# A change to a kernel

A Trainium2 kernel in raw Bass. Each change is traced through the code before it is run; then its result is given, and at the end why.

## The inputs

From the reference program:

~~~python
D_MODEL = 1024
BATCH = 1
SEQ = 256
DEPTH = 2
GRID_W = 64
CTX_LEN = 256
N_EVEN = (DEPTH + 1) // 2
N_ODD = DEPTH // 2
MLSTM_HEADS = 4
MLSTM_DQK = 64
MLSTM_DV = 128
MLSTM_CHUNK = 64
HGRN_HEADS = 4
HGRN_DK = 128
HGRN_DV = 128
HGRN_CHUNK = 32
HYENA_WIDTH = 512
HYENA_GROUPS = 8
HYENA_ORDER = 2
HYENA_EMB = 33
HYENA_FILTER_HIDDEN = 64
HYENA_SHORT = 3
HYENA_TARGET = 1e-2
HYENA_FAST_PCT = 0.3
HYENA_SLOW_PCT = 1.5
RET_HEADS = 4
RET_DQK = 128
RET_DV = 128
RET_CHUNK = 64
ROPE_BASE = 10000.0
N_EXPERTS = 64
TOP_K = 8
EXPERT_HIDDEN = 256
SHARED_HIDDEN = 256
ROUTED_SCALE = 2.5
MOE_BLOCK = 128
DEEPNORM_ALPHA = (2 * DEPTH) ** 0.25
DEEPNORM_BETA = (8 * DEPTH) ** -0.25
EPS = 1e-5
NEG_BIG = -1e30
MLSTM_SPLITS = (MLSTM_HEADS * MLSTM_DQK, MLSTM_HEADS * MLSTM_DQK, MLSTM_HEADS * MLSTM_DV, MLSTM_HEADS * MLSTM_DV, 4 * MLSTM_HEADS)
HGRN_SPLITS = (HGRN_HEADS * HGRN_DK, HGRN_HEADS * HGRN_DV, HGRN_HEADS * HGRN_DK, HGRN_HEADS * HGRN_DK, HGRN_HEADS * HGRN_DV)
~~~

The reference program's inputs, by name, type and shape:

~~~text
x: float32 [1, 256, 1024]
c: float32 [1, 1024]
ctx: float32 [1, 256, 1024]
c_ctx: float32 [1024]
ada_w: float32 [2, 1024, 6144]
ada_b: float32 [2, 6144]
ln_w: float32 [2, 2, 1024]
ln_b: float32 [2, 2, 1024]
even_w_in: float32 [1, 1024, 4112]
mlstm_gate_b: float32 [1, 4, 4]
mlstm_norm_w: float32 [1, 512]
hgrn_lb: float32 [1, 512]
hgrn_norm_w: float32 [1, 512]
even_w_out: float32 [1, 1024, 1024]
odd_w_in: float32 [1, 1024, 3584]
hy_conv_w: float32 [1, 3, 1536]
hy_conv_b: float32 [1, 1536]
hy_f_w1: float32 [1, 33, 64]
hy_f_b1: float32 [1, 64]
hy_f_w2: float32 [1, 64, 64]
hy_f_b2: float32 [1, 64]
hy_f_w3: float32 [1, 64, 64]
hy_f_b3: float32 [1, 64]
hy_f_freq: float32 [1, 64]
hy_f_wout: float32 [1, 64, 2048]
hy_skip: float32 [1, 2, 512]
hy_norm_w: float32 [1, 512]
ret_log_decay: float32 [1, 2, 4]
ret_norm_w: float32 [1, 512]
odd_w_out: float32 [1, 1024, 1024]
router_w: float32 [2, 1024, 64]
router_bias: float32 [2, 64]
exp_w1: float32 [2, 64, 1024, 256]
exp_w3: float32 [2, 64, 1024, 256]
exp_w2: float32 [2, 64, 256, 1024]
sh_w1: float32 [2, 1024, 256]
sh_w3: float32 [2, 1024, 256]
sh_w2: float32 [2, 256, 1024]
~~~

## The kernel

This version passes the check below. Parts that the changes do not touch are left out, as marked.

~~~python
import math
from contextlib import ExitStack
import numpy as np
import concourse.bass as bass
from concourse import mybir
P = 128
D = 1024
KT = D // P
T = 512
NT = T // P
CTX = 256
LAT = 256
TW = 512
HEADS = 4
CHUNK = 32
NCH = T // CHUNK
# ... lines 17 to 50 left out
def shape_tables():
# ... lines 52 to 55 left out
    same = (i[:, None] // CHUNK) == (i[None, :] // CHUNK)
    chunk_of = (i[:, None] // CHUNK == np.arange(P // CHUNK)[None, :]).astype(np.float32)
    iota = np.broadcast_to(np.arange(P, dtype=np.float32), (P, P))
# ... lines 59 to 61 left out
    base = np.concatenate([ident, upper, lower, upper * same, lower * same, chunk_of, iota,
# ... lines 63 to 109 left out
def new_sem(g, name):
    g.n_sems += 1
    sem = g.nc.alloc_semaphore(f"{name}_{g.n_sems}")
    g.sems.append(sem)
    return sem
# ... lines 115 to 133 left out
def load_stage(g):
# ... lines 135 to 139 left out
    with nc.Block() as block:
        @block.sync
        def _(sp):
            for dst, src in loads:
                sp.dma_start(dst, src).then_inc(loaded, 16)
        @block.gpsimd
        def _(pool):
            pool.memset(g.zero_row[:], 0.0).then_inc(zeroed, 1)
            pool.memset(g.ada_rows[:], 0.0).then_inc(zeroed, 1)
            pool.wait_ge(zeroed, 2)
        @block.scalar
        def _(act):
            act.wait_ge(loaded, 16 * len(loads))
            nc.scalar.activation(g.c_act[:], g.c_cols[:], ACT.Silu).then_inc(act_done, 1)
            act.wait_ge(act_done, 1)
class AdaRows:
    PIECES, PER_GROUP = 12, 4
# ... lines 157 to 161 left out
    def load_piece(self, eng, n):
        if n >= self.slots:
            eng.wait_ge(self.used, n - self.slots + 1)
        src = self.g.dram["ada_w"][self.l, n // self.PER_GROUP, n % self.PER_GROUP]
        eng.dma_start(self.ring[:, n % self.slots], src).then_inc(self.loaded[n % self.slots], 16)
# ... lines 167 to 171 left out
        bank = self.g.bank[self.banks[group % 2]]
# ... lines 173 to 204 left out
            def _(sp):
                rows.load(sp)
            @block.tensor
            def _(pe):
                for n in range(rows.PIECES):
                    rows.multiply(pe, n)
            @block.scalar
            def _(act):
                for group in range(3):
                    rows.copy(act, group)
def ada_columns_stage(g, l):
    nc = g.nc
    bias_loaded, turned, added = (new_sem(g, n) for n in ("ada_b_loaded", "ada_turned", "ada_added"))
    with ExitStack() as ctx:
        bias = ctx.enter_context(nc.sbuf_tensor(f"ada_bias{l}", [P, MODS * KT], F32))
        with nc.Block() as block:
            @block.sync
            def _(sp):
                sp.dma_start(bias[:], g.dram["ada_b"][l]).then_inc(bias_loaded, 16)
            @block.tensor
            def _(pe):
                for group in range(3):
                    for c in range(4):
                        last = nc.tensor.transpose(g.bank[group][:, c * P:(c + 1) * P], g.ada_rows[:, group, c * P:(c + 1) * P], g.ident)
                    last.then_inc(turned, 1)
            @block.vector
            def _(dve):
                link = Chain(dve, added)
                dve.wait_ge(bias_loaded, 16)
                mods = g.mods[:, l]
                for group in range(3):
                    dve.wait_ge(turned, group + 1)
                    part = slice(group * 16, group * 16 + 16)
                    src = g.bank[group][:].rearrange("p (c j x) -> p j c x", c=4, x=32)[:, :, :, 0:2]
                    link(nc.vector.tensor_tensor(mods[:, part].rearrange("p (j c) v -> p j c v", j=4), src,
                                                 bias[:, part].rearrange("p (j c) -> p j c", j=4).unsqueeze(3).broadcast_to([P, 4, 4, 2]), ALU.add))
# ... lines 241 to 243 left out
def modulate_stage(g, l, shift, scale, tiles, rows, prefetch):
# ... lines 245 to 247 left out
    turned, modulated, row_ready, row_copied = (new_sem(g, x) for x in ("turned", "modulated", "row_ready", "row_copied"))
    mods = g.mods[:, l]
    with nc.Block() as block:
        @block.sync
        def _(sp):
            prefetch.start(sp)
        @block.tensor
        def _(pe):
            for k in range(KT):
                if k >= 4:
                    pe.wait_ge(modulated, len(streams) * (k - 3))
                for i in tiles:
                    last = nc.tensor.transpose(g.bank[k % 4][:, i * P:(i + 1) * P], g.h[:, i, k * P:(k + 1) * P], g.ident)
                last.then_inc(turned, 1)
            for v in range(2):
                for k in range(KT):
                    col = mods[:, rows * KT + k, v:v + 1].broadcast_to([P, P])
                    last = nc.tensor.matmul(g.bank[4 + 2 * v + k // 4][:, (k % 4) * P:(k % 4 + 1) * P], col, g.ident,
                                            start=True, stop=True)
            last.then_inc(row_ready, 1)
        @block.scalar
        def _(act):
            for k in range(KT):
                act.wait_ge(turned, k + 1)
                for v, a, b in streams:
                    nc.scalar.activation(g.xt[:, k, a:b], g.bank[k % 4][:, a:b], ACT.Identity,
                                         bias=mods[:, shift * KT + k, v:v + 1],
                                         scale=mods[:, scale * KT + k, v:v + 1]).then_inc(modulated, 1)
        @block.vector
        def _(dve):
            dve.wait_ge(row_ready, 1)
            for v in range(2):
                for half in range(2):
                    nc.vector.tensor_copy(g.mod_row[:, v, half * 512:(half + 1) * 512],
                                          g.bank[4 + 2 * v + half][:]).then_inc(row_copied, 1)
# ... lines 283 to 294 left out
        for _ in self.groups[:self.SLOTS]:
            self.load(eng)
def projection_stage(g, weights, jobs, side=None, prefetched=None):
# ... lines 298 to 300 left out
    for gi, (_, kind, tiles, dst, fn) in enumerate(jobs):
        for j in (range(4) if kind == "T" else range(len(tiles))):
            outs.append((gi, kind, tiles, j, dst, fn))
    last_of = {gi: n for n, (gi, *_) in enumerate(outs)}
# ... lines 305 to 309 left out
    silus = [n for n, o in enumerate(outs) if o[-1] == "silu"]
    with ExitStack() as ctx:
# ... lines 312 to 315 left out
        BANKS = 6 if side else 8
        if side:
            side.emptied = emptied
        with nc.Block() as block:
            @block.sync
            def _(sp):
                for gi in range(w_in.next, len(jobs)):
                    if gi >= SLOTS:
                        sp.wait_ge(produced, last_of[gi - SLOTS] + 1)
                    w_in.load(sp)
                if side:
                    side.sync(sp)
            if side:
                @block.gpsimd
                def _(pool):
                    side.load(pool)
            @block.tensor
            def _(pe):
                for n, (gi, kind, tiles, j, dst, fn) in enumerate(outs):
# ... lines 335 to 352 left out
            def _(act):
                for n, (gi, kind, tiles, j, dst, fn) in enumerate(outs):
# ... lines 355 to 357 left out
                    src = g.bank[n % BANKS][:, 0:wd]
                    if fn == "sigmoid":
                        act.wait_ge(produced, n + 1)
                        nc.scalar.activation(dst(j), src, ACT.Sigmoid).then_inc(act_evac, 1)
                    elif fn == "silu":
# ... lines 363 to 366 left out
                        nc.scalar.activation(sig[:, m % 2, 0:wd], src, ACT.Sigmoid).then_inc(squashed, 1)
            @block.vector
            def _(dve):
                for n, (gi, kind, tiles, j, dst, fn) in enumerate(outs):
# ... lines 371 to 373 left out
                    src = g.bank[n % BANKS][:, 0:wd]
                    if fn == "sigmoid":
                        continue
                    if fn == "silu":
                        m = silus.index(n)
                        dve.wait_ge(squashed, m + 1)
                        nc.vector.tensor_tensor(dst(j), src, sig[:, m % 2, 0:wd], ALU.mult).then_inc(dve_evac, 1)
                        continue
                    dve.wait_ge(produced, n + 1)
                    if fn == "heads":
                        src = src.rearrange("p (h d) -> p h d", h=HEADS)
                    if fn == "q_scale" and j < 2:
                        nc.vector.tensor_scalar(dst(j), src, 64.0 ** -0.5, None, ALU.mult).then_inc(dve_evac, 1)
                    else:
                        nc.vector.tensor_copy(dst(j), src).then_inc(dve_evac, 1)
# ... lines 389 to 396 left out
def gates_stage(g, s):
    nc = g.nc
    loaded, made, activated, step, turned = (new_sem(g, x) for x in ("gate_w_loaded", "gates_made", "gate_act", "gate_step", "gate_turned"))
    act_step, moved = new_sem(g, "gate_act_step"), new_sem(g, "gates_moved")
    with ExitStack() as ctx:
# ... lines 402 to 404 left out
        with nc.Block() as block:
            @block.sync
            def _(sp):
                sp.dma_start(wg[:], g.dram["w_gates"]).then_inc(loaded, 16)
                sp.dma_start(gb[:], g.dram["gate_b"]).then_inc(loaded, 16)
            @block.tensor
            def _(pe):
# ... lines 412 to 418 left out
                for d in range(2):
                    for c, src in enumerate((tmp["a"], tmp["m"])):
                        for i in range(NT):
                            at = ((d * 2 + c) * NT + i) * HEADS
                            last = nc.tensor.transpose(g.bank[4][:, at:at + HEADS], src[:, d, i * P:(i + 1) * P],
                                                       g.ident[0:HEADS, 0:HEADS])
                last.then_inc(turned, 1)
            @block.scalar
            def _(act):
                act.wait_ge(made, 1)
                for q in range(4):
                    nc.scalar.activation(tmp["x" if q % 2 else "a"][:, q // 2], g.bank[0][32 * q:32 * q + HEADS, :], ACT.Copy).then_inc(moved, 1)
                act.wait_ge(step, s["n_abs"])
                nc.scalar.activation(tmp["e"][:], tmp["e"][:], ACT.Exp, scale=-1.0).then_inc(act_step, 1)
                act.wait_ge(act_step, 1)
                nc.scalar.activation(tmp["e"][:], tmp["e"][:], ACT.Ln, bias=1.0).then_inc(activated, 1)
                act.wait_ge(turned, 1)
                cols = g.bank[4][:, 0:2 * 2 * NT * HEADS].rearrange("p (d c i) -> p d c i", d=2, c=2)
                nc.scalar.activation(s["a_col"][:], cols[:, :, 0, :], ACT.Copy).then_inc(activated, 1)
                nc.scalar.activation(s["floor_col"][:], cols[:, :, 1, :], ACT.Exp, scale=-1.0).then_inc(activated, 1)
# ... lines 439 to 462 left out
def mlstm_stage(g, s):
    nc = g.nc
    scored, row_max_ready, clamped, exped, weighted, read, summed, step = (
        new_sem(g, x) for x in ("scores_ready", "max_rows_ready", "clamped", "exp_ready", "weights_ready",
                                "scores_used", "values_summed", "dve_step"))
    pool_masked = new_sem(g, "diag_masked")
    units = [(h, d) for h in range(HEADS) for d in range(2)]
    pieces = [(u, j, n, rng) for u, (h, d) in enumerate(units) for j in range(NT)
              for n, rng in enumerate(mlstm_tiles(d, j))]
    tri = {0: g.upper, 1: g.lower}
    with ExitStack() as ctx:
# ... lines 474 to 477 left out
        S = g.bank[0:4]
        ndone = {u: sum(1 for p in pieces if p[0] <= u) for u in range(len(units))}
        ndone[-1] = 0
        with nc.Block() as block:
            @block.sync
            def _(sp):
                sp.dma_start(negsel[:], g.dram["t_negsel"].rearrange("h (a b) -> h a b", a=HEADS)).then_inc(loaded, 16)
            @block.tensor
            def _(pe):
                pe.wait_ge(loaded, 16)
                def scores(u):
# ... lines 489 to 492 left out
                    if d == 0:
                        if u >= 1:
                            pe.wait_ge(weighted, ndone[u - 1])
                        r = slice(64 * (h % 2), 64 * (h % 2) + 64)
                        for j in range(NT):
                            nc.tensor.matmul(S[j][:], s["kT"][r, h // 2, j * P:(j + 1) * P], s["qT"][r, h // 2, :],
                                             start=True, stop=True).then_inc(scored, 1)
# ... lines 500 to 518 left out
            def _(act):
                for n, (u, j, k, (a, b)) in enumerate(pieces):
                    act.wait_ge(clamped, n + 1)
                    w = e[:, u % 2, j, a * P:b * P]
                    nc.scalar.activation(w, w, ACT.Exp).then_inc(exped, 1)
            @block.vector
            def _(dve):
# ... lines 526 to 537 left out
                def weigh(u):
                    h, d = units[u]
                    for n, (uu, j, k, (a, b)) in enumerate(pieces):
# ... lines 541 to 544 left out
                        if k == 0:
                            if d == 0:
                                dve.wait_ge(scored, h * NT + j + 1)
                            link(nc.vector.tensor_tensor(w, w, tri[d], ALU.mult))
                        nc.vector.tensor_tensor(w, w, S[j][:, a * P:b * P], ALU.mult).then_inc(weighted, 1)
                def finish(u):
# ... lines 551 to 561 left out
                    for i in range(NT):
                        src = g.bank[6 + i // 2][:, (i % 2) * 256:(i % 2) * 256 + P]
                        dst = s["y"][:, i, h * P:(h + 1) * P]
                        if d == 0:
                            ins = nc.vector.tensor_scalar(dst, src, inv[:, i:i + 1], None, ALU.mult)
                        else:
                            ins = nc.vector.scalar_tensor_tensor(dst, src, inv[:, i:i + 1], dst, ALU.mult, ALU.add)
# ... lines 569 to 579 left out
def norm_stage(g, y, tiles, groups, center, gate, w_name, mix_base, tag, prefetch=None):
# ... lines 581 to 583 left out
    loaded, step, rooted, turned, copied = (new_sem(g, x) for x in ("norm_w_loaded", "norm_step", "norm_root", "mix_turned", "mix_copied"))
    with ExitStack() as ctx:
# ... lines 586 to 591 left out
        with nc.Block() as block:
            @block.sync
            def _(sp):
                sp.dma_start(w[:], g.dram[w_name]).then_inc(loaded, 16)
                if prefetch:
                    prefetch.start(sp)
            @block.vector
            def _(dve):
                link = Chain(dve, step)
                if center:
                    link(nc.vector.tensor_reduce(st[:, 0], flat, AX.X, ALU.add))
                    link(nc.vector.tensor_scalar(st[:, 0], st[:, 0], 1.0 / width, None, ALU.mult))
                    link(nc.vector.tensor_tensor(flat, flat, st[:, 0].unsqueeze(3).broadcast_to([P, nt, groups, width]), ALU.subtract))
# ... lines 605 to 610 left out
                link(nc.vector.tensor_tensor(flat, flat, st[:, 1].unsqueeze(3).broadcast_to([P, nt, groups, width]), ALU.mult))
                dve.wait_ge(loaded, 16)
                link(nc.vector.tensor_tensor(y, y, w[:].unsqueeze(1).broadcast_to([P, nt, 512]), ALU.mult))
                if gate is not None:
                    link(nc.vector.tensor_tensor(y, y, gate, ALU.mult))
                marks["gated"] = link.n
            @block.scalar
            def _(act):
                act.wait_ge(step, marks["var"])
                nc.scalar.activation(st[:, 1], st[:, 1], ACT.Sqrt).then_inc(rooted, 1)
                for c in range(4):
                    act.wait_ge(turned, c + 1)
                    nc.scalar.activation(g.mix[:, mix_base + c, tiles[0] * P:(tiles[-1] + 1) * P],
                                         g.bank[c][:, 0:nt * P], ACT.Copy).then_inc(copied, 1)
            @block.tensor
            def _(pe):
                pe.wait_ge(step, marks["gated"])
                for c in range(4):
                    for n in range(nt):
                        last = nc.tensor.transpose(g.bank[c][:, n * P:(n + 1) * P], y[:, n, c * P:(c + 1) * P], g.ident)
                    last.then_inc(turned, 1)
def hgrn_stage(g, work, s):
    nc = g.nc
    TILE_CH = P // CHUNK
    SR = 2 * TILE_CH + 1
    (lb_loaded, prep, act_prep, vmasked, zeroed, turned, k1_ready, scored, masked, located, stated, out_ready,
     added) = (new_sem(g, x) for x in (
        "lb_loaded", "hgrn_prep", "hgrn_act", "v_masked", "sc_zeroed", "k1_turned", "k1_ready", "hgrn_scored",
        "hgrn_masked", "s_loc_ready", "state_ready", "hgrn_out_ready", "hgrn_added"))
    lb_step = new_sem(g, "lb_step")
    lb_act = new_sem(g, "lb_act")
    with ExitStack() as ctx:
        sb = lambda n, shape: ctx.enter_context(nc.sbuf_tensor(f"hgrn_{n}", shape, F32))
        lbw = sb("lb", [P, 4, HEADS])
        k, A = (sb(n, [P, HEADS * T]) for n in ("k", "A"))
# ... lines 646 to 652 stand in the diff
        st_more = E.rearrange("p (h s v) -> p h s v", h=HEADS, v=P)
        def state(h, chunk):
            slot = chunk % SR
            return st[:, h, slot] if slot <= TILE_CH else st_more[:, h, slot - TILE_CH - 1]
        def per_chunk(x):
            return x.rearrange("p (c t) -> p c t", t=CHUNK)
        with nc.Block() as block:
            @block.sync
            def _(sp):
                sp.dma_start(lbw[:, 0], g.dram["lb_cols"]).then_inc(lb_loaded, 16)
            @block.scalar
            def _(act):
                act.wait_ge(lb_step, 1)
                nc.scalar.activation(lbw[:, 1], lbw[:, 1], ACT.Exp).then_inc(lb_act, 1)
            @block.vector
            def _(dve):
                link = Chain(dve, lb_step)
                dve.wait_ge(lb_loaded, 16)
                link(nc.vector.tensor_tensor(lbw[:, 1], lbw[:, 0], lbw[:, 0], ALU.subtract))
                dve.wait_ge(lb_act, 1)
                link(nc.vector.reciprocal(lbw[:, 2], lbw[:, 1]))
                link(nc.vector.tensor_tensor(lbw[:, 1], lbw[:, 1], lbw[:, 2], ALU.mult))
                link(nc.vector.tensor_tensor(lbw[:, 2], lbw[:, 1], lbw[:, 1], ALU.subtract))
                link(nc.vector.tensor_scalar(lbw[:, 3], lbw[:, 2], -1.0, 1.0, ALU.mult, ALU.add))
            @block.gpsimd
            def _(pool):
                pool.memset(reset[:], 1.0).then_inc(zeroed, 1)
                pool.wait_ge(zeroed, 1)
                pool.memset(per_chunk(reset[:])[:, :, 0:1], 0.0).then_inc(zeroed, 1)
                pool.memset(sc[:], 0.0).then_inc(zeroed, 1)
                pool.wait_ge(zeroed, 3)
        for d in range(2):
            f = s["f"][d]
            Q2 = f.rearrange("p h t -> p (h t)")
            rev = slice(None, None, -1) if d else slice(None)
            last_t, mid_t = (CHUNK - 1, CHUNK // 2 - 1) if d == 0 else (0, CHUNK // 2)
            tiles = [0, 1, 2, 3] if d == 0 else [1, 0, 3, 2]
            chunk_order = list(range(TILE_CH)) if d == 0 else list(range(TILE_CH))[::-1]
            marks = {}
            ff = f.rearrange("p h t -> p (h t)")
            halves = [slice(0, 2 * T), slice(2 * T, 4 * T)]
            def chunks(half):
                Ac = per_chunk(A[:, half])
                shape = [P, 2 * NCH, CHUNK]
                return Ac, Ac[:, :, mid_t:mid_t + 1].broadcast_to(shape), Ac[:, :, last_t:last_t + 1].broadcast_to(shape)
            prep, act_prep = new_sem(g, "hgrn_prep"), new_sem(g, "hgrn_act")
            with nc.Block() as block:
                @block.vector
                def _(dve):
# ... lines 702 to 709 left out
                    for n, half in enumerate(halves):
                        dve.wait_ge(act_prep, n + 1)
                        for at in range(half.start, half.stop, T):
                            own = slice(at, at + T)
                            link(nc.vector.tensor_tensor_scan(A[:, own][:, rev], reset[:], E[:, own][:, rev], 0.0, ALU.mult, ALU.add))
                        marks["A", half.start] = link.n
                        Ac, mid, end = chunks(half)
                        link(nc.vector.tensor_tensor(per_chunk(D1[:, half]), Ac, mid, ALU.subtract))
                    for n, half in enumerate(halves):
                        dve.wait_ge(act_prep, 4 + 2 * n)
                        link(nc.vector.tensor_tensor(Q1[:, half], E[:, half], q[:, half], ALU.mult))
                        marks["Q1", half.start] = link.n
                    for n, half in enumerate(halves):
                        Ac, mid, end = chunks(half)
                        link(nc.vector.tensor_tensor(per_chunk(K1[:, half]), end, Ac, ALU.subtract))
                        marks["K1", half.start] = link.n
                    for n, half in enumerate(halves):
                        dve.wait_ge(act_prep, 7 + 2 * n)
                        link(nc.vector.tensor_tensor(Q2[:, half], E[:, half], q[:, half], ALU.mult))
                    for n, half in enumerate(halves):
                        dve.wait_ge(act_prep, 10)
                        link(nc.vector.tensor_tensor(D1[:, half], D1[:, half], k[:, half], ALU.mult))
                    for n, half in enumerate(halves):
                        dve.wait_ge(act_prep, 11 + n)
                        link(nc.vector.tensor_tensor(K1[:, half], K1[:, half], k[:, half], ALU.mult))
                @block.scalar
                def _(act):
                    for half in halves:
                        act.wait_ge(prep, marks["floor", half.start])
                        nc.scalar.activation(E[:, half], ff[:, half], ACT.Ln).then_inc(act_prep, 1)
                    for half in halves:
                        act.wait_ge(prep, marks["A", half.start])
                        ends = per_chunk(A[:, half])[:, :, last_t]
                        nc.scalar.activation(dend[:, half.start // CHUNK:half.stop // CHUNK], ends, ACT.Exp).then_inc(act_prep, 1)
                        nc.scalar.activation(E[:, half], A[:, half], ACT.Exp).then_inc(act_prep, 1)
                    for n, half in enumerate(halves):
                        act.wait_ge(prep, marks["Q1", half.start])
                        nc.scalar.activation(E[:, half], D1[:, half], ACT.Exp).then_inc(act_prep, 1)
                        act.wait_ge(act_prep, 7 + 2 * n)
                        nc.scalar.activation(D1[:, half], D1[:, half], ACT.Exp, scale=-1.0).then_inc(act_prep, 1)
# ... lines 750 to 757 stand in the diff
            with nc.Block() as block:
                @block.tensor
                def _(pe):
                    def turn_keys(n):
                        i = tiles[n]
                        if n >= 1:
                            pe.wait_ge(k1_ready, n)
                        for h in range(HEADS):
                            at = h * T + i * P
                            last = nc.tensor.transpose(g.bank[0][:, h * P:(h + 1) * P], K1[:, at:at + P], g.ident)
                        last.then_inc(turned, 1)
                        if n >= 1:
                            pe.wait_ge(masked, n * HEADS)
                        for h in range(HEADS):
                            at = h * T + i * P
                            last = nc.tensor.matmul(g.bank[1][:, h * P:(h + 1) * P], D1[:, at:at + P], Q2[:, at:at + P],
# ... lines 774 to 785 stand in the diff
                        if n + 1 < len(tiles):
                            turn_keys(n + 1)
                            locate(n + 1)
                        if n >= 2:
                            pe.wait_ge(added, n - 1)
                        for h in range(HEADS):
                            pe.wait_ge(masked, n * HEADS + h + 1)
                            out = g.bank[6 + n % 2][:, h * P:(h + 1) * P]
                            nc.tensor.matmul(out, sc[:, d, n % 2, h], s["v"][:, i, h * P:(h + 1) * P], start=True, stop=False, skip_group_check=True)
                            for m, c in enumerate(chunk_order):
                                pe.wait_ge(stated, HEADS * (n * TILE_CH + m)) if n or m else pe.wait_ge(state_zeroed, 1)
                                at = h * T + i * P + c * CHUNK
                                last = nc.tensor.matmul(out[c * CHUNK:(c + 1) * CHUNK, :], Q1[:, at:at + CHUNK], state(h, n * TILE_CH + m),
                                                        start=False, stop=m == TILE_CH - 1, skip_group_check=True)
                        last.then_inc(out_ready, 1)
                @block.scalar
                def _(act):
# ... lines 803 to 820 stand in the diff
                    dve.wait_ge(state_zeroed, 1)
                    def add(n):
                        i = tiles[n]
                        dve.wait_ge(out_ready, n + 1)
                        src = g.bank[6 + n % 2][:]
                        if d == 0:
                            nc.vector.tensor_copy(s["y"][:, i], src).then_inc(added, 1)
                        else:
                            nc.vector.tensor_tensor(s["y"][:, i], s["y"][:, i], src, ALU.add).then_inc(added, 1)
                    for n, i in enumerate(tiles):
                        dve.wait_ge(scored, n + 1)
                        for h in range(HEADS):
                            nc.vector.copy_predicated(sc[:, d, n % 2, h], keep.bitcast(U32), g.bank[1][:, h * P:(h + 1) * P]).then_inc(masked, 1)
                        for m, c in enumerate(chunk_order):
# ... lines 835 to 846 stand in the diff
def residual_stage(g, l, which, tiles, w_out):
    nc = g.nc
    (ln_loaded, produced, step, rooted) = (new_sem(g, x) for x in ("ln_loaded", "y_produced", "ln_step", "ln_root"))
    tag = f"{l}{which}"
    with ExitStack() as ctx:
        ln = ctx.enter_context(nc.sbuf_tensor(f"ln{tag}", [P, 2, D], F32))
        z = ctx.enter_context(nc.sbuf_tensor(f"ln_z{tag}", [P, 2, D], F32))
        stats = ctx.enter_context(nc.sbuf_tensor(f"ln_stats{tag}", [P, 2, 2, 6], F32))
        mv = ctx.enter_context(nc.sbuf_tensor(f"ln_mv{tag}", [P, 4, 4], F32))
        marks = {}
        w = w_out.tile
        with nc.Block() as block:
            @block.sync
            def _(sp):
                sp.dma_start(ln[:], g.dram["ln_rows"][l, which]).then_inc(ln_loaded, 16)
            @block.tensor
            def _(pe):
                pe.wait_ge(w_out.loaded, 16)
                for n, i in enumerate(tiles):
                    for half in range(2):
                        u = 2 * n + half
                        for k in range(KT):
                            last = nc.tensor.matmul(g.bank[u % 8][:], g.mix[:, k, i * P:(i + 1) * P], w[:, k, half * 512:(half + 1) * 512],
                                                    start=k == 0, stop=k == KT - 1)
                        last.then_inc(produced, 1)
            @block.vector
            def _(dve):
                link = Chain(dve, step)
                for n, i in enumerate(tiles):
                    v = 1 if i < 2 else 0
                    zz = z[:, n % 2]
                    for half in range(2):
                        cols = slice(half * 512, (half + 1) * 512)
                        dve.wait_ge(produced, 2 * n + half + 1)
# ... lines 881 to 895 left out
            def _(act):
                for n, i in enumerate(tiles):
                    act.wait_ge(step, marks[n])
                    nc.scalar.activation(mv[:, n, 3:4], mv[:, n, 2:3], ACT.Sqrt).then_inc(rooted, 1)
def expert_residual_stage(g, l, tiles, r, y_dram):
# ... lines 901 to 916 left out
    with ExitStack() as ctx:
        sb = lambda n, shape: ctx.enter_context(nc.sbuf_tensor(f"xln_{n}{l}", shape, F32))
# ... lines 919 to 923 left out
        with nc.Block() as block:
            @block.sync
            def _(sp):
                load_expert(sp, sh_down, g.dram["experts"][l * (EXPERTS + 1), W13 // PIECE:]).then_inc(sh_down_loaded, 16)
                for u in range(nt * PAIRS):
                    if u >= RING:
                        n, j = (u - RING) // PAIRS, (u - RING) % PAIRS
                        by_pe = min(2 * j + 2, BY_PE)
                        sp.wait_ge(rows_used, n * BY_PE + by_pe)
                        if 2 * j + 2 > BY_PE:
                            sp.wait_ge(rows_added, n * BY_DVE + 2 * j + 2 - BY_PE)
                    sp.dma_start(ring[:, u % RING], rows[u // PAIRS, u % PAIRS]).then_inc(fetched[u % RING], 16)
                    if u == 0:
                        sp.dma_start(ln, g.dram["ln_rows"][l, 1]).then_inc(ln_loaded, 16)
# ... lines 938 to 954 left out
            def _(dve):
                link = Chain(dve, step)
                def gather_up(n):
# ... lines 958 to 969 left out
                    for half in range(2):
                        cols = slice(half * 512, (half + 1) * 512)
# ... lines 972 to 998 left out
            def _(act):
                for n in range(nt):
                    for k in range(BY_PE):
                        nc.scalar.activation(diag[:, n * BY_PE + k], g.ident, ACT.Copy, scale=r["gate"][:, n, k:k + 1]).then_inc(diag_made, 1)
                for n in range(nt):
                    act.wait_ge(step, marks["var", n])
                    nc.scalar.activation(mv[:, n, 3:4], mv[:, n, 2:3], ACT.Sqrt).then_inc(rooted, 1)
                    act.wait_ge(step, marks["scale", n])
                    nc.scalar.activation(z[:, n % 2], z[:, n % 2], ACT.Identity, bias=mv[:, n, 3:4], scale=mv[:, n, 2:3]).then_inc(normed, 1)
def moe_input_stage(g, l, tiles, v_dram):
# ... lines 1009 to 1011 left out
    (row_made, row_copied, stepped, shifted, stored, turned, copied) = (new_sem(g, x) for x in (
# ... lines 1013 to 1015 left out
    with ExitStack() as ctx:
# ... lines 1017 to 1020 left out
        with nc.Block() as block:
            @block.tensor
            def _(pe):
                for n, (which, v, half) in enumerate(rows):
                    if n >= 4:
                        pe.wait_ge(row_copied, n - 3)
                    for j in range(4):
                        col = mods[:, which * KT + 4 * half + j, v:v + 1].broadcast_to([P, P])
                        last = nc.tensor.matmul(g.bank[n % 4][:, j * P:(j + 1) * P], col, g.ident, start=True, stop=True)
                    last.then_inc(row_made, 1)
                for n in range(nt):
                    pe.wait_ge(shifted, n + 1)
                    for half in range(2):
# ... lines 1034 to 1039 left out
                        last.then_inc(turned, 1)
            @block.scalar
            def _(act):
                for n, (which, v, half) in enumerate(rows):
                    act.wait_ge(row_made, n + 1)
                    nc.scalar.activation(row_tile(which, v)[:, half * 512:(half + 1) * 512], g.bank[n % 4][:], ACT.Copy).then_inc(row_copied, 1)
                for u in range(2 * nt):
                    n, half = u // 2, u % 2
                    act.wait_ge(turned, u + 1)
                    nc.scalar.activation(g.xt[:, 4 * half:4 * half + 4, tiles[n] * P:(tiles[n] + 1) * P],
                                         g.bank[4 + u % 4][:].rearrange("p (k t) -> p k t", k=4), ACT.Copy).then_inc(copied, 1)
            @block.vector
            def _(dve):
                link = Chain(dve, stepped)
                for n, i in enumerate(tiles):
                    v = 1 if i < 2 else 0
                    dve.wait_ge(row_copied, 6 * streams.index(v) + 4)
                    link(nc.vector.tensor_tensor(vt[:, n], g.h[:, i], vrow[:, 1, v], ALU.mult))
                    nc.vector.tensor_tensor(vt[:, n], vt[:, n], vrow[:, 0, v], ALU.add).then_inc(shifted, 1)
            @block.sync
            def _(sp):
                for n in range(nt):
                    sp.wait_ge(shifted, n + 1)
                    sp.dma_start(v_dram.rearrange("(n p) d -> n p d", p=P)[n], vt[:, n]).then_inc(stored, 16)
                sp.wait_ge(stored, 16 * nt)
# ... lines 1065 to 1073 left out
def routing_stage(g, l, tiles, r):
# ... lines 1075 to 1077 left out
    (loaded, scored, squashed, step, ranked, marked, indexed, listed, laid, weighed) = (new_sem(g, x) for x in (
# ... lines 1079 to 1085 left out
    with ExitStack() as ctx:
        sb = lambda n, shape, dt=F32: ctx.enter_context(nc.sbuf_tensor(f"router_{n}{l}", shape, dt))
# ... lines 1088 to 1107 left out
        with nc.Block() as block:
            @block.sync
            def _(sp):
                sp.dma_start(rw[:], g.dram["router_w"][l]).then_inc(loaded, 16)
                sp.dma_start(rb, g.dram["router_b"][l]).then_inc(loaded, 16)
                load_expert(sp, shared[:, 0:W13], experts[0, 0:W13 // PIECE]).then_inc(sh_loaded, 16)
                for s in range(SLOTS - 2):
                    load_expert(sp, r["w"][:, s], experts[1 + s]).then_inc(r["expert_loaded"][s], 16)
            @block.vector
            def _(dve):
# ... lines 1118 to 1130 left out
                for n in range(nt):
                    link(nc.vector.tensor_copy(chosen_f[:, n], chosen[:, n]))
                    link(nc.vector.tensor_tensor(onehot[:, n], g.iota_e.unsqueeze(1).broadcast_to([P, TOPK, EXPERTS]),
                                                 chosen_f[:, n].unsqueeze(2).broadcast_to([P, TOPK, EXPERTS]), ALU.is_equal))
# ... lines 1135 to 1141 left out
                link(nc.vector.tensor_tensor(posn, g.bank[3][:, 0:nt * EXPERTS].rearrange("p (n e) -> p n e", n=nt),
                                             odd.unsqueeze(1).broadcast_to([P, nt, EXPERTS]), ALU.add))
                for n in range(nt):
                    link(nc.vector.tensor_tensor(prod, onehot[:, n], posn[:, n].unsqueeze(1).broadcast_to([P, TOPK, EXPERTS]), ALU.mult))
# ... lines 1146 to 1151 left out
                for n in range(nt):
                    if n >= 2:
                        dve.wait_ge(indexed, n - 1)
                    link(nc.vector.tensor_tensor(in_slot[:, n % 2], g.iota[:, 0:SB].unsqueeze(1).broadcast_to([P, TOPK, SB]),
                                                 slot[:, n].unsqueeze(2).broadcast_to([P, TOPK, SB]), ALU.is_equal))
                    marks["slot", n] = link.n
                    link(nc.vector.tensor_tensor(in_block[:, n % 2], g.iota[:, 0:NB].unsqueeze(1).broadcast_to([P, TOPK, NB]),
                                                 blk[:, n].unsqueeze(2).broadcast_to([P, TOPK, NB]), ALU.is_equal))
# ... lines 1160 to 1182 left out
                link(nc.vector.scalar_tensor_tensor(r["gate"][:], r["gate"][:], ROUTED_SCALE, tot[:, 1].unsqueeze(2).broadcast_to([P, nt, TOPK]), ALU.mult, ALU.mult))
# ... lines 1184 to 1186 left out
            def _(pe):
                pe.wait_ge(loaded, 32)
                for n, i in enumerate(tiles):
# ... lines 1190 to 1192 left out
                    last.then_inc(scored, 1)
# ... lines 1194 to 1215 left out
            def _(act):
                for n in range(nt):
                    act.wait_ge(scored, n + 1)
                    nc.scalar.activation(sig[:, n], (g.bank[n % 3] if n < 3 else g.bank[7])[:, 0:EXPERTS], ACT.Sigmoid).then_inc(squashed, 1)
                act.wait_ge(sh_up_ready, 1)
                nc.scalar.activation(silu, g.bank[0][:, 0:n_tok], ACT.Silu).then_inc(sh_silu_ready, 1)
                act.wait_ge(indexed, nt)
                nc.scalar.activation(listing, g.bank[4][0:SB, 0:NB], ACT.Copy).then_inc(listed, 1)
            @block.gpsimd
            def _(pool):
                for n in range(nt):
                    pool.wait_ge(step, marks["slot", n])
                    pool.tensor_tensor(in_slot[:, n % 2], in_slot[:, n % 2], val[:, n].unsqueeze(2).broadcast_to([P, TOPK, SB]), ALU.mult).then_inc(marked, 1)
                for n in range(nt):
                    pool.wait_ge(step, marks["picked"])
                    pool.tensor_tensor(onehot[:, n], onehot[:, n], sig[:, n].unsqueeze(1).broadcast_to([P, TOPK, EXPERTS]), ALU.mult).then_inc(weighed, 1)
def blocks_stage(g, l, n_tok, r, v_dram, y_dram):
# ... lines 1233 to 1243 left out
    with ExitStack() as ctx:
        sb = lambda n, shape, dt=F32: ctx.enter_context(nc.sbuf_tensor(f"blk_{n}{l}", shape, dt))
# ... lines 1246 to 1256 left out
        with nc.Block() as block:
# ... lines 1258 to 1274 left out
            def _(pool):
# ... lines 1276 to 1294 left out
                def turned(b):
                    pool.wait_ge(xt_ready, b + 1)
                    pool.sem_inc(gathers_sent, 1)
                def turn(p, q, again=True):
                    b = DEPTH * p + q
                    before = q - DEPTH + 1
                    turned(b)
# ... lines 1302 to 1313 left out
                for q in range(DEPTH - 1):
                    turned(q)
# ... lines 1316 to 1453 left out
        sb = lambda n, shape, dt=F32: ctx.enter_context(nc.sbuf_tensor(f"moe_{n}{l}", shape, dt))
# ... lines 1455 to 1476 left out
                def _(pool):
                    pool.memset(v1[:, :, :, P:P + 1], 1.0).then_inc(ones, 1)
                    pool.wait_ge(ones, 1)
# ... lines 1480 to 1514 left out
        last = ctx.enter_context(g.nc.sbuf_tensor("hy_next2", [P, 2 * HYW], F32))
# ... lines 1516 to 1534 left out
class HyenaFilters:
# ... lines 1536 to 1541 left out
    BANKS = (6, 7)
# ... lines 1543 to 1545 left out
        sb = lambda n, shape: ctx.enter_context(g.nc.sbuf_tensor(f"hyf_{n}", shape, F32))
# ... lines 1547 to 1554 left out
    def load(self, eng):
        for dst, name in self.loads:
            src = self.g.dram[name]
            if name == "t_decay":
                src = src.rearrange("p (a b c) -> p a b c", a=2, b=2)
            eng.dma_start(dst, src).then_inc(self.loaded, 16)
        for prefetch in self.then:
            prefetch.start(eng)
    def sync(self, sp):
        self.shifts.clear_ends(sp)
        for turn, stream in enumerate(STREAM_ORDER):
# ... lines 1566 to 1616 left out
def hyena_stage(g, u, filt, tables, shifts):
# ... lines 1618 to 1621 left out
    with ExitStack() as ctx:
        sb = lambda n, shape: ctx.enter_context(nc.sbuf_tensor(f"hy_{n}", shape, F32))
# ... lines 1624 to 1632 left out
        with nc.Block() as block:
            @block.vector
            def _(dve):
                link = Chain(dve, step)
                def convolve(stream):
                    part = slice(stream * HYW, (stream + 1) * HYW)
# ... lines 1639 to 1699 left out
            def _(act):
                for order in range(2):
                    for c in range(2):
                        for f in range(2):
                            act.wait_ge(kspec, 4 * order + 2 * c + f + 1)
                            nc.scalar.activation(ker[:, order, c, f], g.bank[4 * order + 2 * c + f][:], ACT.Copy).then_inc(kcopied, 1)
class RetentionSide:
# ... lines 1707 to 1728 left out
    def act(self, act, h):
# ... lines 1730 to 1735 left out
        for d, dst in enumerate((self.decays[:, h], self.back[:, h % 2])):
            self.g.nc.scalar.activation(dst, self.delta[:, d], ACT.Exp, scale=self.lg[:, d, h:h + 1]).then_inc(self.exped, 1)
    def rotate(self, dve, src, i, output):
# ... lines 1739 to 1742 left out
        for h in range(HEADS):
            xs = src[:, h * P:(h + 1) * P].rearrange("p (a b c) -> p a b c", a=2, b=2)
# ... lines 1745 to 1748 left out
        cos = self.tab[:, 0, i].unsqueeze(1).broadcast_to([P, HEADS, P])
        s3 = src.rearrange("p (h d) -> p h d", h=HEADS)
        link(nc.vector.tensor_tensor(s3, s3, cos, ALU.mult))
        link(nc.vector.tensor_tensor(src, src, self.rot, ALU.add))
# ... lines 1753 to 1766 left out
def retention_stage(g, q, k, v, y, e):
    nc = g.nc
    turned, copied, scored, weighted, summed, ycopied = (new_sem(g, x) for x in (
        "qk_turned", "qk_copied", "ret_scored", "ret_weighted", "ret_summed", "ret_copied"))
    with ExitStack() as ctx:
        sb = lambda n, shape: ctx.enter_context(nc.sbuf_tensor(f"ret_{n}", shape, F32))
        qT, kT = sb("qT", [P, HEADS, LAT]), sb("kT", [P, HEADS, T])
        with nc.Block() as block:
# ... lines 1775 to 1787 left out
            def _(pe):
                for h in range(HEADS):
# ... lines 1790 to 1794 left out
                    last.then_inc(turned, 1)
# ... lines 1796 to 1798 left out
                    last.then_inc(turned, 1)
                pe.wait_ge(copied, 2 * HEADS)
                for h in range(HEADS):
                    if h >= 2:
                        pe.wait_ge(weighted, NT * (h - 1))
                    for j in range(NT):
                        nc.tensor.matmul(g.bank[2 * (h % 2) + j // 2][:, (j % 2) * LAT:(j % 2 + 1) * LAT], kT[:, h, j * P:(j + 1) * P], qT[:, h],
                                         start=True, stop=True).then_inc(scored, 1)
# ... lines 1807 to 1810 left out
            def _(act):
                for h in range(HEADS):
                    act.wait_ge(turned, 2 * h + 1)
                    nc.scalar.activation(qT[:, h], g.bank[2 * (h % 2)][:, 0:LAT], ACT.Copy, scale=float(P) ** -0.5).then_inc(copied, 1)
                    act.wait_ge(turned, 2 * h + 2)
                    nc.scalar.activation(kT[:, h], g.bank[2 * (h % 2) + 1][:], ACT.Copy).then_inc(copied, 1)
            @block.vector
            def _(dve):
                for h in range(HEADS):
                    for j in range(NT):
                        dve.wait_ge(scored, h * NT + j // 2 * 2 + 2)
                        nc.vector.tensor_tensor(e[:, h, j], e[:, h, j], g.bank[2 * (h % 2) + j // 2][:, (j % 2) * LAT:(j % 2 + 1) * LAT], ALU.mult).then_inc(weighted, 1)
                    if h >= 1:
                        finish(dve, h - 1)
                finish(dve, HEADS - 1)
# ... lines 1826 to 1857 left out
def build(nc, dram, out):
    g = Net()
    g.nc, g.dram, g.n_sems, g.sems = nc, dram, 0, []
    with ExitStack() as ctx:
        sb = lambda n, shape: ctx.enter_context(nc.sbuf_tensor(n, shape, F32))
        g.h = sb("h", [P, NT, D])
        g.xt = sb("xt", [P, KT, T])
        c0 = 5 * P + P // CHUNK
# ... lines 1866 to 1871 left out
        g.chunk_of = g.base[:, 5 * P:c0]
# ... lines 1873 to 1877 left out
        g.bank = [ctx.enter_context(nc.psum_tensor(f"bank{i}", [P, 512], F32)) for i in range(8)]
# ... lines 1879 to 1893 left out
            def _(sp):
                sp.dma_start(out.rearrange("b (i p) d -> p (b i) d", p=P), g.h[:, 2:4]).then_inc(stored, 16)
                sp.wait_ge(stored, 16)
def on_rows(a):
    return np.ascontiguousarray(np.broadcast_to(a[..., None, :, :] if a.ndim > 1 else a[None, None, :], a.shape[:-2] + (P,) + a.shape[-2:] if a.ndim > 1 else (P, 1) + a.shape))
def layout(i):
# ... lines 1900 to 1908 left out
    a["ln_rows"] = np.broadcast_to(ln[:, :, None], (L, 2, P, 2, D))
# ... lines 1910 to 1917 left out
    for n in ("mlstm_norm_w", "hgrn_norm_w", "ret_norm_w", "hy_norm_w"):
        a[n] = np.broadcast_to(i[n][0][None], (P, 512))
    a["lb_cols"] = i["hgrn_lb"][0].reshape(HEADS, P).T
    a["hy_conv"] = np.broadcast_to(np.concatenate([i["hy_conv_w"][0], i["hy_conv_b"]], 0)[None], (P, 4, 3 * HYW))
# ... lines 1922 to 1925 left out
    a["hy_skip"] = np.broadcast_to(i["hy_skip"][0][None], (P, 2, HYW))
    a["ret_lg"] = np.broadcast_to(i["ret_log_decay"][0][None], (P, 2, HEADS))
    a["router_w"] = i["router_w"].reshape(L, KT, P, EXPERTS).transpose(0, 2, 1, 3)
    a["router_b"] = np.broadcast_to(i["router_bias"][:, None], (L, P, EXPERTS))
# ... lines 1930 to 1941 left out
def kernel(**inputs):
# ... lines 1943 to 1946 left out
    dram = {k[3:]: nc.dram_tensor(k, v.shape, F32, kind="ExternalInput").ap() for k, v in arrays.items()}
# ... lines 1948 to 1950 left out
~~~

## The check

Each version is built for the chip and then run in the instruction-level simulator with its race detector on. The run must end, and the outputs must be finite and agree with the reference within bounds. A version can fail by a data race, a semaphore race, a deadlock, NaN or inf, wrong values, a read of memory that it has not written, or a refusal by the build. The simulator fills memory that was never written with NaN and refuses most reads of bytes that still belong to an earlier tile.

## Change 1, to the kernel above

~~~diff
--- before.py
+++ after.py
@@ -646,7 +646,6 @@
         E, D1, Q1, K1 = (work[:, i * HEADS * T:(i + 1) * HEADS * T] for i in range(4))
         reset = sb("reset", [P, T])
         dend = sb("dend", [P, HEADS * NCH])
-        vmask = sb("vmask", [P, 2, HEADS, TILE_CH * P])
         k1t = sb("k1t", [P, 2, HEADS, P])
         sc = sb("sc", [P, 2, 2, HEADS, P])
         st = sb("state", [P, HEADS, TILE_CH + 1, P])
@@ -750,8 +749,8 @@
                     for half in halves:
                         act.wait_ge(prep, marks["K1", half.start])
                         nc.scalar.activation(K1[:, half], K1[:, half], ACT.Exp).then_inc(act_prep, 1)
-            (vmasked, turned, k1_ready, scored, masked, located, stated, out_ready, added) = (new_sem(g, x) for x in (
-                "v_masked", "k1_turned", "k1_ready", "hgrn_scored", "hgrn_masked", "s_loc_ready", "state_ready",
+            (turned, k1_ready, scored, masked, located, stated, out_ready, added) = (new_sem(g, x) for x in (
+                "k1_turned", "k1_ready", "hgrn_scored", "hgrn_masked", "s_loc_ready", "state_ready",
                 "hgrn_out_ready", "hgrn_added"))
             keep = g.tri_chunk[d]
             state_zeroed = new_sem(g, "state_zeroed")
@@ -774,12 +773,15 @@
                                                     start=True, stop=True)
                         last.then_inc(scored, 1)
                     def locate(n):
+                        i = tiles[n]
                         pe.wait_ge(k1_ready, n + 1)
-                        pe.wait_ge(vmasked, n + 1)
                         if n >= 1:
                             pe.wait_ge(stated, HEADS * TILE_CH * n)
                         for h in range(HEADS):
-                            nc.tensor.matmul(g.bank[2 + h][:], k1t[:, n % 2, h], vmask[:, n % 2, h], start=True, stop=True).then_inc(located, 1)
+                            for c in range(TILE_CH):
+                                own = slice(c * CHUNK, (c + 1) * CHUNK)
+                                nc.tensor.matmul(g.bank[2 + c][:, h * P:(h + 1) * P], k1t[own, n % 2, h], s["v"][own, i, h * P:(h + 1) * P],
+                                                 start=True, stop=True).then_inc(located, 1)
                     turn_keys(0)
                     locate(0)
                     for n, i in enumerate(tiles):
@@ -803,18 +805,8 @@
                     for n, i in enumerate(tiles):
                         act.wait_ge(turned, n + 1)
                         if n >= 2:
-                            act.wait_ge(located, HEADS * (n - 1))
+                            act.wait_ge(located, HEADS * TILE_CH * (n - 1))
                         nc.scalar.activation(k1t[:, n % 2], g.bank[0][:].rearrange("p (h t) -> p h t", h=HEADS), ACT.Copy).then_inc(k1_ready, 1)
-                @block.gpsimd
-                def _(pool):
-                    for n, i in enumerate(tiles):
-                        if n >= 2:
-                            pool.wait_ge(located, HEADS * (n - 1))
-                        for h in range(HEADS):
-                            src = s["v"][:, i, h * P:(h + 1) * P].unsqueeze(1).broadcast_to([P, TILE_CH, P])
-                            last = pool.tensor_tensor(vmask[:, n % 2, h].rearrange("p (c v) -> p c v", v=P), src,
-                                                      g.chunk_of.unsqueeze(2).broadcast_to([P, TILE_CH, P]), ALU.mult)
-                        last.then_inc(vmasked, 1)
                 @block.vector
                 def _(dve):
                     nc.vector.memset(st[:, :, 0], 0.0).then_inc(state_zeroed, 1)
@@ -835,12 +827,12 @@
                             gc = n * TILE_CH + m
                             for h in range(HEADS):
                                 if m == 0:
-                                    dve.wait_ge(located, n * HEADS + h + 1)
+                                    dve.wait_ge(located, (n * HEADS + h + 1) * TILE_CH)
                                 if gc >= 1:
                                     dve.wait_ge(stated, HEADS * (gc - 1) + h + 1)
                                 at = h * NCH + i * TILE_CH + c
                                 nc.vector.scalar_tensor_tensor(state(h, gc + 1), state(h, gc), dend[:, at:at + 1],
-                                                               g.bank[2 + h][:, c * P:(c + 1) * P], ALU.mult, ALU.add).then_inc(stated, 1)
+                                                               g.bank[2 + c][:, h * P:(h + 1) * P], ALU.mult, ALU.add).then_inc(stated, 1)
                         if n:
                             add(n - 1)
                     add(len(tiles) - 1)
~~~

### Trace

1. The diff, hunk by hunk.
   - Line 646: the SBUF tensor `vmask` [P, 2, 4, 512] is dropped.
   - Line 750: semaphore `vmasked` leaves the per-direction tuple.
   - Line 774: `locate(n)` goes from 4 matmuls (one per head, bank 2 + h, 512 columns) to 16 (head h, chunk c; rows 32c to 32c+31 of `k1t` and `s["v"]`; bank 2 + c, columns 128h to 128h+127), each with a `located` increment.
   - Line 803: ScalarE's wait becomes `HEADS * TILE_CH * (n - 1)`. The GpSimd block is removed.
   - Line 835: VectorE's wait becomes `(n * HEADS + h + 1) * TILE_CH`, and its PSUM operand is now `g.bank[2 + c][:, h * P:(h + 1) * P]`.

2. Removed storage and semaphore. `vmask` was written by the GpSimd block and read by the old matmul, and both are gone. `vmasked` was incremented by GpSimd and waited on at `pe.wait_ge(vmasked, n + 1)`, and both are gone. The per-direction tuple has nine names before and eight after: turned, k1_ready, scored, masked, located, stated, out_ready, added. Its right side lists eight strings over the two lines. The stage-level tuple still makes a `vmasked`, unused. The removed block also held one wait on `located`, which guarded only `vmask` slot reuse. Nothing is left waiting on a missing increment.

3. Arithmetic. The old product was the sum over 128 tokens of k1t[t, :] times v[t, :] times chunk_of[t, c], in columns c*128 of bank 2 + h. `chunk_of` is 1 where t // 32 == c, so the sum reduces to rows 32c to 32c+31. The new matmul contracts exactly those rows, with `i = tiles[n]` defined inside `locate`. For d=1, n=0, i is 1, the same tile that `turn_keys(0)` uses for K1. The consumer reads bank 2 + c at column h*128, matching the new layout. Values agree.

4. Operand legality. Stationary is `k1t[own, n % 2, h]`: 32 partitions, 128 columns. Moving is `s["v"][own, i, ...]`: 32 partitions, 128 columns. Both start at partition 32c, that is 0, 32, 64 or 96, the row-tile starts allowed by the Trainium skill on TensorE. The output is 128 partitions by 128 fp32 columns, 512 bytes inside one 2 KiB bank. c=3 gives bank 5, still below banks 6 and 7 used by `out`. Legal.

5. Do two row tiles write one bank at once? The PSUM page of the Trainium skill warns that TensorE writes from different row tiles into one bank × quadrant collide. The order is (h=0: c=0,1,2,3), (h=1: c=0,...). Row tile c goes only to bank 2 + c, so adjacent matmuls from different row tiles target different banks, and a bank repeats only from its own row tile. The mapping by c closes this.

6. Do the start flags clear anything live? Each matmul has `start=True, stop=True`, so head 1's matmul into bank 2 clears the written bits of head 0's columns but leaves the data. No later matmul accumulates there. Closed.

7. `k1t` slot reuse. Each `locate` gives 16 increments. ScalarE at n=2 waits `4*4*1 = 16`, all of locate(0), before rewriting slot 0. At n=3 it waits 32, all of locate(1), before slot 1. PE's `pe.wait_ge(k1_ready, n + 1)` precedes each read. MATMULs complete in program order, so the count identifies the matmuls. Sound.

8. Rewriting banks 2 to 5 for the next tile. `pe.wait_ge(stated, HEADS * TILE_CH * n)`: at n=1, 16 updates, meaning every m and h of tile 0 has read its PSUM operand; at n=3, 48. Writes of a new tile cannot meet reads of the old one.

9. VectorE's read against PE's writes of the same tile. At n=0, m=0, h=0 the wait is `(0*4 + 0 + 1)*4 = 4`. The first four matmuls are (h0,c0) to (h0,c3), so the bytes of head 0 have landed. For h=1 the value is 8, for h=2 12, for h=3 16. At n=3 the values are 52, 56, 60, 64, and 64 is the full total. As data dependence this is right and there is no deadlock: none of the 16 matmuls waits on anything inside the loop.

10. Is the bank quiet when that read starts? For d=0, m=0, c=0 VectorE reads `g.bank[2][:, 0:128]` once `located` is 4. PE's next matmul, number 5, is (h1,c0), writing `g.bank[2][:, 128:256]`; number 9 writes columns 256:384 of the same bank and number 13 columns 384:512. PE has no wait between number 4 and number 5. So the VectorE read of bank 2 and the PE write of bank 2 are unordered, on all four quadrants. The columns are disjoint, but the PSUM page states that a different address in the same bank × quadrant still collides, and asks for guarding by bank × quadrant.

11. Could another wait order them? Before the read VectorE has `dve.wait_ge(scored, n + 1)`, which PE reaches before `locate(n)`, and four `copy_predicated` operations on bank 1, which prove nothing about matmuls 5 to 16. The `stated` wait for gc ≥ 1 is on VectorE's own earlier updates. On PE's side, `stated` at n ≥ 1 covers only the previous tile. Nothing closes it.

12. The old layout for comparison: head h had bank 2 + h, so while VectorE read bank 2, PE wrote banks 3, 4, 5. The per-head wait was enough because a head was a bank. The new layout makes a bank a chunk, yet the wait stays per head. In d=1, `chunk_order` starts at c=3: VectorE reads bank 5 after 4 increments while matmul 8, (h1,c3), writes bank 5. At h=1 and h=2 the same exposure recurs with later heads. At h=3 the wait is 16n+16, so m=1, 2, 3 are safe.

13. The bank-wide wait appears elsewhere: `dve.wait_ge(scored, h * NT + j // 2 * 2 + 2)` in `retention_stage` waits for both halves of a bank before reading either. The changed loop has no counterpart.

14. Does timing happen to hide it? At later tiles `locate(n + 1)` is issued before PE's output matmuls for tile n, while VectorE may be busy with `add(n - 1)` or masking, so some passes may find all 16 done. At n=0 VectorE may finish its four masking copies before `locate(0)` ends and be released at count 4, with twelve matmuls still to go. An overlap is plausible, and a detector working from ordering alone needs none.

15. Weighing. Arithmetic, shapes, slot reuse and semaphore totals hold. The one fault is the m=0 read of bank 2 + c for heads 0 to 2 against PE's writes of later heads into that bank, unordered in both directions and on every tile. The forecast is a PSUM bank conflict between TensorE and VectorE in `hgrn_stage`, first met at d=0, n=0, bank 2. The remaining doubt is whether the detector reports disjoint columns of one bank.

Verdict before the run: it fails with a data race (chance of passing: 10 in 100).

### Result

The version failed with a data race.

~~~text
PsumBankConflict: PSUM bank conflict (core 0): DVE READ(bank2) and the earlier PE WRITE(bank2) both use PSUM bank 2, partitions 0-31, and nothing orders them: the earlier instruction is PE instruction #709 and engine DVE is only synchronized with PE instructions through #700.
Prior Instruction I-2107 :  PE Matmult out=[dt.float32@bank2_set+384:[[512, 128], [1, 128]]] in=[dt.float32@h_v_set+384:[[2048, 32], [1, 128]], dt.float32@hgrn_k1t_set+384:[[1024, 32], [1, 128]]] start_tensor_calc=True stop_tensor_calc=True tile_size=(32, 128) tile_position=(0, 0)  update:S[s_loc_ready_83]++1
Current Instruction I-2379 : DVE TensorScalarPtr wait:S[s_loc_ready_83]>=4 out=[dt.float32@hgrn_state_set+128:[[2560, 128], [1, 128]]] in=[dt.float32@hgrn_state_set:[[2560, 128], [1, 128]], dt.float32@hgrn_dend_set:[[64, 128], [1, 1]], dt.float32@bank2_set:[[512, 128], [1, 128]]] op0=AluOpType.mult reverse0=False op1=AluOpType.add reverse1=False apply_transpose=False is_tensor_scalar_addr=False is_scalar_tensor_tensor=True is_tensor_tensor_scan=False negate_second_output=False  update:S[state_ready_84]++1
~~~

## Trying a fix

Steps 9 to 12 found this. The VectorE read of `bank2` waits for `s_loc_ready_83` >= 4, PE #700; #709, nine later, is matmul 13 (h=3, c=0), writing `bank2` at +384. The `located` wait must cover all sixteen matmuls of the tile.

~~~diff
--- before.py
+++ after.py
@@ -828,5 +828,5 @@
                             for h in range(HEADS):
                                 if m == 0:
-                                    dve.wait_ge(located, (n * HEADS + h + 1) * TILE_CH)
+                                    dve.wait_ge(located, (n + 1) * HEADS * TILE_CH)
                                 if gc >= 1:
                                     dve.wait_ge(stated, HEADS * (gc - 1) + h + 1)
~~~

With 16, 32, 48 and 64 as the counts, every write to banks 2 to 5 for a tile precedes VectorE's first read of them. The next tile's writes still wait for all `stated` updates of this tile. `locate(n)` needs only `k1_ready` and the previous tile's `stated`, so the larger count forms no cycle. The remaining doubt is a second fault hidden behind the first, perhaps over the row tiles, but each bank has only one row tile. Chance of passing: 92 in 100.

The patched version passed the check.

The pass confirms that waiting for the whole tile orders VectorE's reads after the writes; the patched version was not run on a chip. It cures the fault and keeps the sixteen small matmuls, giving up the overlap of early heads' updates with later matmuls. "must cover all sixteen" holds for d=1, whose first bank is written last by matmul 16; at d=0, heads 0 to 2 needed only 13.

## Why change 1 failed

The rule comes from the PSUM page of the Trainium skill: two engines must not use one PSUM bank × quadrant unordered, even at disjoint columns. Before the change each head had its own bank 2 + h, written by one matmul, so the per-head `located` count covered every write into the bank that VectorE then read.

A chip would be harmed whenever the accesses overlap: the same page reports `PSUM_COLLISION`, status 1004 and mostly wrong data for colliding reads. Whether they overlap in this kernel was not run.

The trace in hindsight. Steps 10 and 11 decided it, and both hold. The result settles the doubt in step 15: the checker does report disjoint columns of one bank. Step 14's timing of VectorE against `locate(0)` was an estimate, and the verdict did not need it. The pass of the patched version agrees with the trace's finding of no second fault on the simulator.

To carry over. When a change re-maps which loop index selects the PSUM bank, check that every TensorE write into the bank × quadrants that a reader uses is ordered before or after the read, whatever its columns. Here the later heads' writes of the same tile had to be counted in the reader's wait, while the next tile's writes already waited for the reads.
